# A change to a kernel

A Trainium2 kernel in raw Bass. Each change is traced through the code before it is run; then its result is given, and at the end why.

## The inputs

From the reference program:

~~~python
D_MODEL = 1024
BATCH = 1
SEQ = 256
DEPTH = 2
MLA_HEADS = 8
MLA_NOPE = 64
MLA_ROPE = 32
MLA_V = 64
Q_LORA = 384
KV_LORA = 256
DSA_HEADS = 8
DSA_HEAD_DIM = 64
IDX_HEADS = 8
IDX_DIM = 32
TOPK_MAX = 256
D_FF = 2816
N_EXPERTS = 8
TOP_K = 2
D_FF_EXPERT = 3584
ROPE_THETA = 10000.0
Q_BLOCK = 128
NORM_EPS = 1e-5
MAX_POS_OFFSET = 1024
ALPHA = (2 * DEPTH) ** 0.25
BETA = (8 * DEPTH) ** -0.25
N_DENSE = (DEPTH + 1) // 2
N_MOE = DEPTH // 2
IN_SIZES = (
    Q_LORA,
    KV_LORA,
    MLA_ROPE,
    DSA_HEADS * DSA_HEAD_DIM,
    DSA_HEADS * DSA_HEAD_DIM,
    DSA_HEADS * DSA_HEAD_DIM,
    IDX_HEADS * IDX_DIM,
    IDX_DIM,
    IDX_HEADS,
    2 * D_MODEL,
)
D_IN = sum(IN_SIZES)
kernel_name = "hybrid_mla_dsa_deepnorm_moe"
_drawn_inputs = setup_inputs
def setup_inputs(seed: int = 0) -> dict:
    key = jax.random.key(seed)
    ks = jax.random.split(key, 24)
    def nrm(k, shape, fan_in, s=1.0):
        return jax.random.normal(k, shape, jnp.float32) * (s * fan_in ** -0.5)
    def gain(k, shape):
        return 1.0 + 0.01 * jax.random.normal(k, shape, jnp.float32)
    x = jax.random.normal(ks[0], (BATCH, SEQ, D_MODEL), jnp.float32)
    offset = jax.random.randint(ks[1], (BATCH, 1), 0, MAX_POS_OFFSET, dtype=jnp.int32)
    positions = offset + jnp.arange(SEQ, dtype=jnp.int32)[None, :]
    return {
        "x": x,
        "positions": positions,
        "w_in": nrm(ks[2], (DEPTH, D_MODEL, D_IN), D_MODEL),
        "mla_q_norm": gain(ks[3], (DEPTH, Q_LORA)),
        "w_uq": nrm(ks[4], (DEPTH, Q_LORA, MLA_HEADS * (MLA_NOPE + MLA_ROPE)), Q_LORA),
        "mla_kv_norm": gain(ks[5], (DEPTH, KV_LORA)),
        "w_ukv": nrm(ks[6], (DEPTH, KV_LORA, MLA_HEADS * (MLA_NOPE + MLA_V)), KV_LORA),
        "w_o_mla": nrm(ks[7], (DEPTH, MLA_HEADS * MLA_V, D_MODEL), MLA_HEADS * MLA_V, BETA),
        "w_o_dsa": nrm(ks[8], (DEPTH, DSA_HEADS * DSA_HEAD_DIM, D_MODEL), DSA_HEADS * DSA_HEAD_DIM, BETA),
        "w_out": nrm(ks[9], (DEPTH, D_MODEL, D_MODEL), D_MODEL, BETA),
        "ln1_g": gain(ks[10], (DEPTH, D_MODEL)),
        "ln1_b": 0.01 * jax.random.normal(ks[11], (DEPTH, D_MODEL), jnp.float32),
        "ln2_g": gain(ks[12], (DEPTH, D_MODEL)),
        "ln2_b": 0.01 * jax.random.normal(ks[13], (DEPTH, D_MODEL), jnp.float32),
        "dense_w1": nrm(ks[14], (N_DENSE, D_MODEL, D_FF), D_MODEL),
        "dense_w3": nrm(ks[15], (N_DENSE, D_MODEL, D_FF), D_MODEL),
        "dense_w2": nrm(ks[16], (N_DENSE, D_FF, D_MODEL), D_FF, BETA),
        "moe_router": nrm(ks[17], (N_MOE, D_MODEL, N_EXPERTS), D_MODEL),
        "moe_w1": nrm(ks[18], (N_MOE, N_EXPERTS, D_MODEL, D_FF_EXPERT), D_MODEL),
        "moe_w3": nrm(ks[19], (N_MOE, N_EXPERTS, D_MODEL, D_FF_EXPERT), D_MODEL),
        "moe_w2": nrm(ks[20], (N_MOE, N_EXPERTS, D_FF_EXPERT, D_MODEL), D_FF_EXPERT, BETA),
    }
def setup_inputs(seed=0):
    import zlib
    import numpy as np
    out = dict(_drawn_inputs(seed))
    spreads = {}
    factors = {'mla_q_norm': 8.0, 'mla_kv_norm': 8.0, 'ln1_g': 2.971, 'ln2_g': 2.952, 'ln2_b': 3.467}
    for name, (base, spread) in spreads.items():
        noise = np.random.default_rng([zlib.crc32(name.encode()), seed]).standard_normal(out[name].shape)
        drawn = base * np.exp(spread * noise) if base else spread * noise
        out[name] = __import__('jax').numpy.asarray(drawn.astype(out[name].dtype))
    for name, factor in factors.items():
        out[name] = (out[name] * factor).astype(out[name].dtype)
    return out
~~~

## The kernel

This version passes the check below. Parts that the changes do not touch are left out, as marked.

~~~python
from contextlib import ExitStack
import concourse.bass as bass
from concourse import mybir
ALU = mybir.AluOpType
ACT = mybir.ActivationFunctionType
F32 = mybir.dt.float32
F32R = mybir.dt.float32r
I32 = mybir.dt.int32
AX_X = mybir.AxisListType.X
P = 128
D = 1024
SEQ = 256
T = SEQ // P
DEPTH = 2
KD = D // P
HEADS = 8
NOPE, ROPE, VDIM = 64, 32, 64
QK = NOPE + ROPE
Q_LORA, KV_LORA = 384, 256
DH = 64
IDX_HEADS, IDX_DIM = 8, 32
N_SEL = min(256, SEQ // 4)
D_FF = 2816
EXPERTS = 8
D_FFE = 3584
EPS = 1e-5
ALPHA = (2 * DEPTH) ** 0.25
# ... lines 28 to 36 left out
C_IW = C_IK + IDX_DIM
C_GA = C_IW + IDX_HEADS
C_GB = C_GA + D
D_IN = C_GB + D
W = 512
CHUNKS = [(c, min(W, D_IN - c)) for c in range(0, D_IN, W)]
NCH = len(CHUNKS)
DENSE = [(c, min(W, D_FF - c)) for c in range(0, D_FF, W)]
NG = D_FFE // W
CAP = P
# ... lines 47 to 52 stand in the diff
TWO_PI = 6.283185307179586
# ... lines 54 to 57 left out
NF = RQ + RD
UNIT = 4 * W
RAW = 7
SPLIT = 3
HEAD, REST = 0, 1
DG = len(DENSE)
PER_DENSE = 6 * DG
def ffn_units(groups):
    units = []
    for g in range(groups):
        units += [("w1", g, 0), ("w1", g, 1), ("w3", g, 0), ("w3", g, 1)]
        if g:
            units += [("w2", g - 1, 0), ("w2", g - 1, 1)]
# ... lines 71 to 77 stand in the diff
JOB = ffn_units(NG)
# ... lines 79 to 89 left out
def build(nc, a, out):
    ctx = ExitStack()
    with ctx:
        def sb(name, shape, dt=F32):
            return ctx.enter_context(nc.sbuf_tensor(name, shape, dt))
        def sem(name):
            return ctx.enter_context(nc.semaphore(name))
# ... lines 97 to 111 left out
        xT = put("xT", [P, 2, KD, SEQ], r_xT, F32R)
        qm = put("qm", [P, T, HEADS * QK], r_xT)
        r_proj = region(T * D_IN * 4)
        proj = put("proj", [P, T, D_IN], r_proj)
# ... lines 116 to 136 left out
        oT = put("oT", [P, 2, 2, 4, SEQ], r_qT, F32R)
        relu = put("relu", [P, 4, 384], r_kT)
        lnp = put("lnp", [P, 2, D], r_kT)
# ... lines 140 to 149 left out
        hT = put("hT", [P, 2, 4, SEQ], r_proj + 8192, F32R)
        xeT = put("xeT", [P, 2, KD, CAP], r_proj + 16384, F32R)
        y = put("y", [P, T, D], r_proj + 24576)
        oe = put("oe", [P, D], r_dT)
        pick = put("pick", [P, T, CAP], r_km)
        comb_at = put("comb_at", [P, T, CAP], r_km + 1024)
        combT = put("combT", [P, SEQ], r_km + 2048)
        slot_no = put("slot_no", [P, 2 * CAP], r_km + 3072)
        before = put("before", [P, P], r_km + 4096)
        ones = put("ones", [P, P], r_km + 4608)
        wr = put("wr", [P, KD * EXPERTS], r_km + 5120)
        wrs = put("wrs", [P, 2, KD * EXPERTS], r_km + 5376, F32R)
# ... lines 162 to 172 left out
        stat = fixed("stat", [P, T, 2, 6])
        mv = fixed("mv", [P, T, 2])
        rstd = fixed("rstd", [P, T, 2])
# ... lines 176 to 181 left out
        jobs = fixed("jobs", [1, 32], I32)
        assert where[0] <= nc.sbuf_usable_end
        bank = [ctx.enter_context(nc.psum_tensor(f"bank{i}", [P, W], F32)) for i in range(8)]
# ... lines 185 to 191 stand in the diff
        sin_in, trig_done, tables = sem("sin_in_ready"), sem("trig_done"), sem("rope_tables_ready")
        proj_mm, proj_ev = sem("proj_mm"), sem("proj_evacuated")
        idx_roped, dsa_roped, kr_roped, qm_roped = (sem(n) for n in ("idx_roped", "dsa_roped", "kr_roped", "qm_roped"))
        idx_tr, idx_ev, dots_mm, relu_ev, scored, selected = (
            sem(n) for n in ("idx_turned", "idx_evacuated", "dots_mm", "relu_ready", "head_scored", "keys_selected"))
# ... lines 197 to 203 left out
        o_tr, oT_ev, y_mm, merged, m_tr, m_ev, out_mm = (
            sem(n) for n in ("heads_turned", "heads_evacuated", "branches_mm", "merged", "merged_turned", "merged_evacuated", "out_mm"))
        ln_var, ln_rstd, ln_done, x_tr, x_ev = (sem(n) for n in ("ln_variance", "ln_rstd", "ln_done", "x_turned", "x_evacuated"))
        w1_mm, w3_mm, silu_ev, hid_ev, h_tr, h_ev, w2_mm = (
            sem(n) for n in ("w1_mm", "w3_mm", "silu_ready", "hidden_ready", "hidden_turned", "hidden_evacuated", "w2_mm"))
# ... lines 209 to 211 left out
        gat_mm, gat_ev, comb_tr, comb_ev, oe_ev, sc_mm, y_add = (
            sem(n) for n in ("gather_mm", "gather_evacuated", "combine_turned", "combine_evacuated", "expert_out_ready", "scatter_mm", "y_added"))
# ... lines 214 to 272 left out
        def make_rest(dve, n):
            _, k, cols = source(STREAM[n])
            dve.wait_ge(heads_made, n + 1)
            dve.tensor_tensor(split[:, n % SPLIT, REST, 0:k * cols], raw[:, n % RAW, 0:k * cols],
                              split[:, n % SPLIT, HEAD, 0:k * cols].bitcast(F32), ALU.subtract).then_inc(rests_made, 1)
        def job_head(act, j, m):
            n = FIRST + m
            act.wait_ge(landed[n % RAW], j * (16 * PER_JOB // RAW) + 16 * (n // RAW + 1))
            if m < SPLIT:
                act.wait_ge(*used_up(STREAM[n - SPLIT]))
            act.wait_ge(*job_used_up(j, m - SPLIT))
            act.copy(split[:, n % SPLIT, HEAD, :], raw[:, n % RAW, :]).then_inc(heads_made, 1)
        def job_rest(dve, j, m):
            n = FIRST + m
            dve.wait_ge(heads_made, PER_JOB * j + (n + 1))
            dve.tensor_tensor(split[:, n % SPLIT, REST, :], raw[:, n % RAW, :],
                              split[:, n % SPLIT, HEAD, :].bitcast(F32), ALU.subtract).then_inc(rests_made, 1)
        block = ctx.enter_context(nc.Block())
        def crowded_experts(eng, body):
            many = eng.value_load(jobs[0:1, 2 * EXPERTS:2 * EXPERTS + 1], min_val=0, max_val=4)
            with eng.If(many > 0):
                with eng.Fori(0, EXPERTS) as e:
                    crowded = eng.value_load(jobs[0:1, bass.ds(e, 1)], min_val=0, max_val=1)
# ... lines 296 to 301 stand in the diff
            for n, unit in enumerate(STREAM):
                if n >= RAW:
                    sp.wait_ge(rests_made, n - RAW + 1)
                src, k, cols = source(unit)
                sp.dma_start(as_weights(raw[:, n % RAW, :], k, cols), src).then_inc(landed[n % RAW], 16)
            def expert_stream(j, e):
                for m, (kind, g, half) in enumerate(JOB):
                    n = FIRST + m
                    w = a["moe_" + kind][0][e]
                    src = by_k(w, half * W, W, 4 * g, 4) if kind == "w2" else by_k(w, g * W, W, 4 * half, 4)
                    sp.wait_ge(rests_made, PER_JOB * j + (n - RAW + 1))
                    sp.dma_start(as_weights(raw[:, n % RAW, :], 4, W), src).then_inc(landed[n % RAW], 16)
            with sp.Fori(0, EXPERTS) as e:
# ... lines 315 to 323 stand in the diff
            pool.memset(ones[:, :], 1.0).then_inc(slot_ids, 1)
            pool.wait_ge(slot_ids, 2)
            pool.affine_select(out=before[:, :], in_=ones[:, :], compare_op=ALU.is_gt, fill=0.0,
                               base=0, pattern=[[1, P]], channel_multiplier=-1).then_inc(slot_ids, 1)
            pool.iota(slot_no[:, :], pattern=[[1, 2 * CAP]], base=0, channel_multiplier=0,
                      allow_small_or_imprecise_dtypes=True).then_inc(slot_ids, 1)
            pool.wait_ge(slot_ids, 4)
            pool.wait_ge(routed, 1)
            def one_hots(j, e, half):
                ids = slot_no[:, half * CAP:(half + 1) * CAP]
                pool.wait_ge(comb_put, j + CREDIT)
# ... lines 335 to 337 left out
                pool.wait_ge(gat_mm, 2 * j + CREDIT)
# ... lines 339 to 352 left out
        def _(pool):
            n = [0]
            def step(ins):
                n[0] += 1
                ins.then_inc(pool_step, 1)
                pool.wait_ge(pool_step, n[0])
# ... lines 359 to 367 left out
            for l in range(DEPTH):
                for t in range(T):
                    k = T * l + t + 1
                    pool.wait_ge(ms_ready, k)
                    pool.tensor_tensor(rms[:, t, 2:4], rms[:, t, 0:2], expo[:, :].to_broadcast([P, 2]), ALU.pow).then_inc(rms_ready, 1)
                for s in range(2):
                    if l == 1 and s == 1:
                        pool_experts(pool)
                    for t in range(T):
                        k = T * (2 * l + s) + t + 1
                        pool.wait_ge(ln_var, k)
                        pool.tensor_tensor(rstd[:, t, 1:2], rstd[:, t, 0:1], expo[:, :], ALU.pow).then_inc(ln_rstd, 1)
        def load_ln(act, l, s):
            g, b = (("ln1_g", "ln1_b"), ("ln2_g", "ln2_b"))[s]
# ... lines 382 to 392 stand in the diff
                for t in range(T):
# ... lines 394 to 398 left out
            def turned(g):
                k = DENSE[g][1] // P
                for t in range(T):
                    act.wait_ge(h_tr, T * g + t + 1)
                    act.copy(hT[:, HEAD, 0:k, t * P:(t + 1) * P], blocks(bank[2 * t], k)).then_inc(h_ev, 1)
            for m, (kind, g, half) in enumerate(ffn_units(DG)):
                if (kind, half) == ("w1", 1):
                    silus(g)
                if (kind, half) == ("w2", 1) and g + 1 < DG:
                    turned(g + 1)
# ... lines 409 to 430 stand in the diff
                        act.wait_ge(w1_mm, NG * j + (T * DG + g + 1))
                        act.wait_ge(hid_ev, NG * j + (T * DG + max(g - 1, 0)))
                        act.activation(silu[:, g % 2, :], bank[2 * (g % 2)][:, :], ACT.Silu).then_inc(silu_ev, 1)
                    if m + SPLIT < PER_JOB:
                        job_head(act, j, m + SPLIT)
                    if up_end and g:
                        turned(g - 1)
                    if (kind, g, half) == ("w2", 1, 1):
# ... lines 439 to 456 stand in the diff
            act.dma_start(invf[:, :], a["inv_freq"].partition_broadcast(P)).then_inc(small_in, 16)
            for l in range(DEPTH):
# ... lines 459 to 470 left out
            for l in range(DEPTH):
                first = LAYER * l
                def head(m):
                    if first + m < FIRST:
                        make_head(act, first + m)
# ... lines 476 to 571 left out
                for m in range(2):
# ... lines 573 to 587 stand in the diff
                    act_dense(act)
                    turned_x(2)
                else:
# ... lines 591 to 597 stand in the diff
                    k = T * g + t + 1
                    dve.wait_ge(silu_ev, k)
                    dve.wait_ge(w3_mm, k)
                    if g:
                        dve.wait_ge(h_tr, k - T)
                    dve.tensor_tensor(hid[:, t, 0:n], silu[:, t, 0:n], bank[1 + 2 * t][:, 0:n], ALU.mult).then_inc(hid_ev, 1)
            def turned(g):
                k = DENSE[g][1] // P
                for t in range(T):
                    dve.wait_ge(h_ev, T * g + t + 1)
                    rest_of(dve, [hT[:, i, 0:k, t * P:(t + 1) * P] for i in (HEAD, REST)], blocks(bank[2 * t], k), h_rest)
            for m, (kind, g, half) in enumerate(ffn_units(DG)):
                if (kind, half) == ("w3", 1):
                    hidden(g)
                if (kind, half) == ("w2", 1) and g + 1 < DG:
# ... lines 613 to 628 stand in the diff
                dve.wait_ge(route_mm, t + 1)
                step(dve.tensor_copy(r_list[:, t, 0:EXPERTS], lg[:, 0:EXPERTS]))
# ... lines 631 to 657 left out
            step(dve.tensor_tensor(jobs[0:1, E:2 * E], s4[:, E:2 * E], over[:, E:2 * E], ALU.subtract))
# ... lines 659 to 670 stand in the diff
                    dve.wait_ge(w3_mm, NG * j + k)
                    dve.wait_ge(h_tr, NG * j + (k - (2 if g else 1)))
# ... lines 673 to 679 stand in the diff
                    if m + SPLIT < PER_JOB:
# ... lines 681 to 698 stand in the diff
            n = [0]
            def step(ins):
                n[0] += 1
                ins.then_inc(dve_step, 1)
                dve.wait_ge(dve_step, n[0])
# ... lines 704 to 729 left out
            def rope(v, t, heads, d, tab, done=None):
# ... lines 731 to 739 left out
                    step(ins)
# ... lines 741 to 775 stand in the diff
            dve.wait_ge(consts, 1)
            for l in range(DEPTH):
                first = LAYER * l
                def rest(m):
                    if first + m < FIRST:
                        make_rest(dve, first + m)
# ... lines 782 to 909 left out
                for m in range(2):
# ... lines 911 to 950 stand in the diff
            return pe.matmul(out_, act_[HEAD], w[REST], start=False, stop=last)
        def split_ready(pe, n):
            pe.wait_ge(rests_made, n + 1)
        def x_at(k, t):
# ... lines 955 to 961 stand in the diff
                split_ready(pe, n)
                return halves(n, *source(u)[1:])
            def chunk(c, half):
                n = CHUNKS[c][1]
# ... lines 966 to 971 stand in the diff
                        ins = product(pe, bank[k % 4][:, 0:n], x_at(4 * half + i, t), cols(w, i),
# ... lines 973 to 975 left out
                if not half:
                    ins.then_inc(half_mm, 1)
# ... lines 978 to 1088 left out
            for m in range(2):
                for t in range(T):
                    pe.wait_ge(o_ev, 4 * l + 2 * m + t + 1)
                    for k in range(4):
# ... lines 1093 to 1124 stand in the diff
                    for i in range(DENSE[g][1] // P):
                        ins = tp(bank[2 * t][:, i * P:(i + 1) * P], hid[:, t, i * P:(i + 1) * P])
                    ins.then_inc(h_tr, 1)
            for m, (kind, g, half) in enumerate(ffn_units(DG)):
# ... lines 1129 to 1132 left out
                if kind == "w2":
                    pe.wait_ge(h_rest, T * (g + 1))
                    for t in range(T):
# ... lines 1136 to 1147 stand in the diff
                            ins = product(pe, bank[2 * t + b][:, 0:n_hid], x_at(4 * half + i, t), cols(w, i),
# ... lines 1149 to 1151 left out
                    if not half:
# ... lines 1153 to 1162 stand in the diff
            pe.wait_ge(chosen, 1)
# ... lines 1164 to 1167 left out
            pe.matmul(b[:, E:2 * E], before[:, :], r_sel[:, 1, :], start=False, stop=True)
# ... lines 1169 to 1175 stand in the diff
                pe.wait_ge(comb_ev, j + CREDIT)
                for h in range(2):
                    for i in range(4):
                        for t in range(T):
# ... lines 1180 to 1185 stand in the diff
                    pe.wait_ge(h_rest, NG * j + (g0 + g))
# ... lines 1187 to 1189 left out
                for m, (kind, g, half) in enumerate(JOB):
                    n = FIRST + m
                    w = halves(n, 4, W)
# ... lines 1193 to 1209 stand in the diff
                        full, first_half, b1 = (w1_mm, w1_half, 0) if kind == "w1" else (w3_mm, w3_half, 1)
# ... lines 1211 to 1216 left out
                    if (kind, g, half) == ("w2", 1, 1):
                        pe.wait_ge(comb_put, j + (1 + CREDIT))
# ... lines 1219 to 1265 stand in the diff
    import numpy as np
# ... lines 1267 to 1280 left out
~~~

## The check

Each version is built for the chip and then run in the instruction-level simulator with its race detector on. The run must end, and the outputs must be finite and agree with the reference within bounds. A version can fail by a data race, a semaphore race, a deadlock, NaN or inf, wrong values, a read of memory that it has not written, or a refusal by the build. The simulator fills memory that was never written with NaN and refuses most reads of bytes that still belong to an earlier tile.

## Change 1, to the kernel above

~~~diff
--- before.py
+++ after.py
@@ -47,6 +47,7 @@
 MASKED = -1e30
 TAKEN = -3e38
 FLOOR = -3.2e38
+SCATTER = ((2, 3), (1, 4))
 CREDIT = 1
 UNUSED = 3e38
 ROUND = 1.5 * 2 ** 23
@@ -71,7 +72,7 @@
     return units + [("w2", groups - 1, 0), ("w2", groups - 1, 1)]
 def mixer_units(l):
     return ([("in", l, c, k) for c in range(NCH) for k in range(2)] + [("uq", l, 0), ("uq", l, 1), ("ukv", l)]
-            + [(w, l, h) for h in range(2) for w in ("oa", "ob")] + [("out", l, h, k) for h in range(2) for k in range(2)])
+            + [(w, l, h) for h in range(2) for w in ("oa", "ob")] + [("out", l, h, k) for k in range(2) for h in range(2)])
 MIXER = len(mixer_units(0))
 LAYER = MIXER + PER_DENSE
 STREAM = mixer_units(0) + ffn_units(DG) + mixer_units(1)
@@ -185,7 +186,7 @@
         landed = [sem(f"landed{i}") for i in range(RAW)]
         heads_made, rests_made = sem("unit_heads_made"), sem("unit_rests_made")
         x_in, small_in, router_in, lnp_in, out_done = (sem(n) for n in ("x_in", "small_in", "router_in", "lnp_in", "out_done"))
-        half_mm, ya_mm, w1_half, w3_half = (sem(n) for n in ("first_halves_mm", "mla_branch_mm", "w1_first_half_mm", "w3_first_half_mm"))
+        half_mm, w2_tile, ya_mm, w1_half, w3_half = (sem(n) for n in ("first_halves_mm", "w2_first_tile_mm", "mla_branch_mm", "w1_first_half_mm", "w3_first_half_mm"))
         c_rest, o_rest, m_rest, x_rest, h_rest, gat_rest, wr_ready = (
             sem(n) for n in ("latents_rest", "heads_rest", "merged_rest", "x_rest", "hidden_rest", "gathered_rest", "router_split"))
         consts = sem("consts_ready")
@@ -296,6 +297,12 @@
                     with eng.If(crowded > 0):
                         rank = eng.value_load(jobs[0:1, bass.ds(e + EXPERTS, 1)], min_val=0, max_val=4)
                         body(rank + EXPERTS, e)
+            return many
+        def all_jobs(eng, job):
+            job(0, True)
+            with eng.Fori(1, EXPERTS) as e:
+                job(e, False)
+            return crowded_experts(eng, lambda j, e: job(j, False))
         @block.sync
         def _(sp):
             sp.dma_start(x[:, :, :], a["x"][0].rearrange("(t p) d -> p t d", p=P)).then_inc(x_in, 16)
@@ -315,9 +322,10 @@
                 expert_stream(e, e)
             sp.wait_ge(routed, 1)
             crowded_experts(sp, expert_stream)
-            sp.wait_ge(ln_done, 2 * DEPTH)
-            sp.dma_start(out[0].rearrange("(t p) d -> p t d", p=P), x[:, :, :]).then_inc(out_done, 16)
-            sp.wait_ge(out_done, 16)
+            for t in range(T):
+                sp.wait_ge(ln_done, T * (2 * DEPTH - 1) + t + 1)
+                sp.dma_start(out[0, t * P:(t + 1) * P, :], x[:, t, :]).then_inc(out_done, 16)
+            sp.wait_ge(out_done, T * 16)
         def pool_experts(pool):
             pool.wait_ge(merged, 4 * DEPTH)
             pool.memset(r_list[:, :, EXPERTS:16], UNUSED).then_inc(slot_ids, 1)
@@ -382,11 +390,13 @@
             if s == 0:
                 act.wait_ge(y_mm, 4 * (l + 1))
             else:
-                act.wait_ge(ln_done, 2 * l + 1)
+                act.wait_ge(ln_done, T * (2 * l + 1))
             act.dma_start(lnp[:, 0, :], a[g][l:l + 1, :].partition_broadcast(P)).then_inc(lnp_in, 16)
             act.dma_start(lnp[:, 1, :], a[b][l:l + 1, :].partition_broadcast(P)).then_inc(lnp_in, 16)
         def blocks(b, k):
             return b[:, 0:k * P].rearrange("p (k s) -> p k s", k=k)
+        def slots_of(g):
+            return slice(g % 2 * CAP, (g % 2 + 1) * CAP)
         def act_dense(act):
             def silus(g):
                 n = DENSE[g][1]
@@ -409,22 +419,30 @@
                 if (kind, g, half) == ("w3", 0, 1):
                     turned(0)
                 make_head(act, MIXER + m + SPLIT)
-        def act_experts(act):
+        def router_weights(act):
             act.wait_ge(slot_ids, 4)
             act.dma_start(wr[:, :].rearrange("p (k e) -> p k e", k=KD), a["moe_router"][0].rearrange("(k p) e -> p k e", p=P)).then_inc(router_in, 16)
             act.wait_ge(router_in, 16)
             act.copy(wrs[:, HEAD, :], wr[:, :]).then_inc(wr_ready, 1)
+        def act_experts(act):
             act.wait_ge(chosen, 1)
             act.activation(r_exp, r_exp, ACT.Exp).then_inc(exp_done, 1)
-            def job(j):
+            def expert_out(j, h):
+                act.wait_ge(w2_mm, 2 * NG * j + (2 * (DG + NG) - 1 + h))
+                act.wait_ge(sc_mm, 4 * j + CREDIT)
+                act.copy(oe[:, h * W:(h + 1) * W], bank[4 + h][:, :]).then_inc(oe_ev, 1)
+            def job(j, is_first):
                 def turned(g):
                     act.wait_ge(h_tr, NG * j + (T * DG + g + 1))
-                    act.copy(hT[:, HEAD, :, 0:CAP], blocks(bank[6], 4)).then_inc(h_ev, 1)
-                for m in range(SPLIT):
-                    job_head(act, j, m)
+                    act.copy(hT[:, HEAD, :, slots_of(g)], blocks(bank[6], 4)).then_inc(h_ev, 1)
+                for h in range(2):
+                    job_head(act, j, h)
+                    if not is_first:
+                        expert_out(j - 1, h)
                 for h in range(2):
                     act.wait_ge(gat_mm, 2 * j + (h + 1 + CREDIT))
                     act.copy(xeT[:, HEAD, 4 * h:4 * h + 4, :], blocks(bank[6 + h], 4)).then_inc(gat_ev, 1)
+                job_head(act, j, 2)
                 for m, (kind, g, half) in enumerate(JOB):
                     up_end = (kind, half) == ("w1", 1)
                     if up_end:
@@ -439,18 +457,13 @@
                         act.wait_ge(comb_tr, j + (1 + CREDIT))
                         act.wait_ge(sc_mm, 4 * j + CREDIT)
                         act.copy(combT[:, :], bank[7][:, 0:SEQ]).then_inc(comb_ev, 1)
-                    if (kind, g, half) == ("w2", NG - 2, 1):
+                    if (kind, g, half) == ("w2", NG - 2, 0):
                         turned(NG - 1)
-                act.wait_ge(w2_mm, 2 * NG * j + 2 * (DG + NG) - 1)
-                act.wait_ge(sc_mm, 4 * j + CREDIT)
-                act.copy(oe[:, 0:W], bank[4][:, :]).then_inc(oe_ev, 1)
-                act.wait_ge(w2_mm, 2 * NG * j + 2 * (DG + NG))
-                act.copy(oe[:, W:D], bank[5][:, :]).then_inc(oe_ev, 1)
             act.sem_inc(comb_ev, CREDIT)
             act.sem_inc(oe_ev, CREDIT)
-            with act.Fori(0, EXPERTS) as e:
-                job(e)
-            crowded_experts(act, lambda j, e: job(j))
+            extra = all_jobs(act, job)
+            for h in range(2):
+                expert_out(extra + (EXPERTS - 1), h)
         @block.scalar
         def _(act):
             act.dma_start(posi[:, :], a["positions"].rearrange("o (t p) -> p (o t)", p=P), allow_slow_non_contiguous=True).then_inc(small_in, 16)
@@ -573,15 +586,20 @@
                     for t in range(T):
                         act.wait_ge(o_tr, 4 * l + 2 * m + t + 1)
                         act.copy(oT[:, HEAD, m, :, t * P:(t + 1) * P], blocks(bank[2 * m + t], 4)).then_inc(oT_ev, 1)
-                for m in range(21, 25):
+                def turned_merged(h):
+                    for t in range(T):
+                        act.wait_ge(m_tr, 4 * l + 2 * h + t + 1)
+                        act.copy(xT[:, HEAD, 4 * h:4 * h + 4, t * P:(t + 1) * P], blocks(bank[4 * (1 - h) + t], 4)).then_inc(m_ev, 1)
+                for m in range(21, 29):
                     head(m + SPLIT)
-                load_ln(act, l, 0)
-                for t in range(T):
-                    for h in range(2):
-                        act.wait_ge(m_tr, 4 * l + 2 * t + h + 1)
-                        act.copy(xT[:, HEAD, 4 * h:4 * h + 4, t * P:(t + 1) * P], blocks(bank[2 * t + h], 4)).then_inc(m_ev, 1)
-                for m in range(25, 29):
-                    head(m + SPLIT)
+                    if m == 23:
+                        turned_merged(0)
+                    if m == 24:
+                        load_ln(act, l, 0)
+                    if m == 25:
+                        turned_merged(1)
+                if l == 1:
+                    router_weights(act)
                 turned_x(2 * l + 1)
                 load_ln(act, l, 1)
                 if l == 0:
@@ -591,7 +609,7 @@
                     act_experts(act)
         def rest_of(dve, dst, src, done):
             return dve.tensor_tensor(dst[REST], src, dst[HEAD].bitcast(F32), ALU.subtract).then_inc(done, 1)
-        def dve_dense(dve, step):
+        def dve_dense(dve, step, layer_norm, first_half_stats, add_residual):
             def hidden(g):
                 n = DENSE[g][1]
                 for t in range(T):
@@ -613,16 +631,16 @@
                     turned(g + 1)
                 if (kind, g, half) == ("w3", 0, 1):
                     turned(0)
+                if m == PER_DENSE - 2:
+                    dve.wait_ge(w2_mm, 2 * DG - 1)
+                    first_half_stats(lambda t: add_residual(t, 0, 4 + 2 * t))
                 if m < PER_DENSE - 1:
                     make_rest(dve, MIXER + m + SPLIT)
-            dve.wait_ge(w2_mm, 2 * DG)
-            for t in range(T):
-                for h in range(2):
-                    step(dve.scalar_tensor_tensor(out=x[:, t, h * W:(h + 1) * W], in0=x[:, t, h * W:(h + 1) * W], scalar=ALPHA,
-                                                  in1=bank[4 + 2 * t + h][:, :], op0=ALU.mult, op1=ALU.add))
+            def second_half(t):
+                dve.wait_ge(*((w2_mm, 2 * DG) if t else (w2_tile, 2 * DG)))
+                add_residual(t, 1, 5 + 2 * t)
+            layer_norm(1, x, second_half, 2)
         def dve_experts(dve, step):
-            dve.wait_ge(wr_ready, 1)
-            dve.tensor_tensor(wrs[:, REST, :], wr[:, :], wrs[:, HEAD, :].bitcast(F32), ALU.subtract).then_inc(wr_ready, 1)
             dve.wait_ge(slot_ids, 4)
             for t in range(T):
                 lg = bank[6 + t]
@@ -659,12 +677,21 @@
             dve.tensor_copy(jobs[0:1, 2 * E:2 * E + 1], s4[:, 2 * E - 1:2 * E]).then_inc(routed, 1)
             for t in range(T):
                 step(dve.tensor_scalar(y[:, t, :], x[:, t, :], ALPHA, None, ALU.mult))
-            def job(j):
-                for m in range(SPLIT):
+            def add_up(j):
+                for h in range(2):
+                    for t in range(T):
+                        dve.wait_ge(sc_mm, 4 * j + (2 * h + t + 1 + CREDIT))
+                        dve.tensor_tensor(y[:, t, h * W:(h + 1) * W], y[:, t, h * W:(h + 1) * W], bank[SCATTER[h][t]][:, :], ALU.add).then_inc(y_add, 1)
+            def job(j, is_first):
+                for m in range(2):
                     job_rest(dve, j, m)
                 for h in range(2):
                     dve.wait_ge(gat_ev, 2 * j + (h + 1))
                     rest_of(dve, [xeT[:, i, 4 * h:4 * h + 4, :] for i in (HEAD, REST)], blocks(bank[6 + h], 4), gat_rest)
+                if not is_first:
+                    dve.wait_ge(y_add, 4 * j - 4 + CREDIT)
+                    add_up(j - 1)
+                job_rest(dve, j, 2)
                 def hidden(g):
                     k = T * DG + g + 1
                     dve.wait_ge(silu_ev, NG * j + k)
@@ -673,7 +700,7 @@
                     dve.tensor_tensor(hid[:, g % 2, :], silu[:, g % 2, :], bank[1 + 2 * (g % 2)][:, :], ALU.mult).then_inc(hid_ev, 1)
                 def turned(g):
                     dve.wait_ge(h_ev, NG * j + (T * DG + g + 1))
-                    rest_of(dve, [hT[:, i, :, 0:CAP] for i in (HEAD, REST)], blocks(bank[6], 4), h_rest)
+                    rest_of(dve, [hT[:, i, :, slots_of(g)] for i in (HEAD, REST)], blocks(bank[6], 4), h_rest)
                 for m, (kind, g, half) in enumerate(JOB):
                     if (kind, half) == ("w3", 1):
                         hidden(g)
@@ -681,18 +708,11 @@
                         job_rest(dve, j, m + SPLIT)
                     if (kind, half) == ("w1", 1) and g:
                         turned(g - 1)
-                    if (kind, g, half) == ("w2", NG - 2, 1):
+                    if (kind, g, half) == ("w2", NG - 2, 0):
                         turned(NG - 1)
-                dve.wait_ge(y_add, 4 * j + CREDIT)
-                for h in range(2):
-                    for t in range(T):
-                        dve.wait_ge(sc_mm, 4 * j + (2 * h + t + 1 + CREDIT))
-                        dve.tensor_tensor(y[:, t, h * W:(h + 1) * W], y[:, t, h * W:(h + 1) * W], bank[2 * t + h][:, :], ALU.add).then_inc(y_add, 1)
             dve.sem_inc(y_add, CREDIT)
-            with dve.Fori(0, EXPERTS) as e:
-                job(e)
-            crowded_experts(dve, lambda j, e: job(j))
-            extra = dve.value_load(jobs[0:1, 2 * EXPERTS:2 * EXPERTS + 1], min_val=0, max_val=4)
+            extra = all_jobs(dve, job)
+            add_up(extra + (EXPERTS - 1))
             dve.wait_ge(y_add, 4 * extra + (4 * EXPERTS + CREDIT))
         @block.vector
         def _(dve):
@@ -741,35 +761,51 @@
                 else:
                     ins.then_inc(done[0], 1)
                     dve.wait_ge(done[0], done[1])
-            def rest_x(k):
-                for t in range(T):
-                    for h in range(2):
-                        dve.wait_ge(x_ev, 4 * k + 2 * t + h + 1)
-                        rest_of(dve, [xT[:, i, 4 * h:4 * h + 4, t * P:(t + 1) * P] for i in (HEAD, REST)], blocks(bank[2 * t + h], 4), x_rest)
+            def rest_x(k, t, h):
+                dve.wait_ge(x_ev, 4 * k + 2 * t + h + 1)
+                rest_of(dve, [xT[:, i, 4 * h:4 * h + 4, t * P:(t + 1) * P] for i in (HEAD, REST)], blocks(bank[2 * t + h], 4), x_rest)
+            def add_residual(t, h, b):
+                step(dve.scalar_tensor_tensor(out=x[:, t, h * W:(h + 1) * W], in0=x[:, t, h * W:(h + 1) * W], scalar=ALPHA,
+                                              in1=bank[b][:, :], op0=ALU.mult, op1=ALU.add))
             def heads_of(v, heads):
                 return v.rearrange("p (h d) -> p h d", h=heads)
-            def layer_norm(k, src, while_power=()):
-                for t in range(T):
-                    for h in range(2):
-                        ins = dve.bn_stats(stat[:, t, h, :], src[:, t, h * W:(h + 1) * W])
-                    step(ins)
+            def half_stats(src, t, h):
+                step(dve.bn_stats(stat[:, t, h, :], src[:, t, h * W:(h + 1) * W]))
+            def first_half_stats(add, src=x):
+                for t in range(T):
+                    add(t)
+                    half_stats(src, t, 0)
+            def layer_norm(k, src, second_half, turned=None):
+                def statistics(t):
+                    second_half(t)
+                    half_stats(src, t, 1)
                     step(dve.bn_aggr(mv[:, t, :], stat[:, t, :, :].rearrange("p a b -> p (a b)")))
                     dve.tensor_scalar(rstd[:, t, 0:1], mv[:, t, 1:2], EPS, None, ALU.add).then_inc(ln_var, 1)
-                for unit in while_power:
-                    make_rest(dve, unit)
-                for t in range(T):
+                def centre(t):
+                    dve.wait_ge(lnp_in, 32 * (k + 1))
+                    step(dve.scalar_tensor_tensor(out=x[:, t, :], in0=src[:, t, :], scalar=mv[:, t, 0:1], in1=lnp[:, 0, :],
+                                                  op0=ALU.subtract, op1=ALU.mult))
+                def scale(t):
                     dve.wait_ge(ln_rstd, T * k + t + 1)
-                    step(dve.tensor_scalar(x[:, t, :], src[:, t, :], mv[:, t, 0:1], rstd[:, t, 1:2], ALU.subtract, ALU.mult))
-                    dve.wait_ge(lnp_in, 32 * (k + 1))
-                    step(dve.tensor_tensor(x[:, t, :], x[:, t, :], lnp[:, 0, :], ALU.mult))
-                    ins = dve.tensor_tensor(x[:, t, :], x[:, t, :], lnp[:, 1, :], ALU.add)
-                    if t == T - 1:
-                        ins.then_inc(ln_done, 1)
-                        dve.wait_ge(ln_done, k + 1)
-                    else:
-                        step(ins)
+                    dve.scalar_tensor_tensor(out=x[:, t, :], in0=x[:, t, :], scalar=rstd[:, t, 1:2], in1=lnp[:, 1, :],
+                                             op0=ALU.mult, op1=ALU.add).then_inc(ln_done, 1)
+                statistics(0)
+                centre(0)
+                scale(0)
+                statistics(1)
+                if turned is not None:
+                    rest_x(turned, 0, 0)
+                centre(1)
+                if turned is not None:
+                    rest_x(turned, 0, 1)
+                scale(1)
+                if turned is not None:
+                    rest_x(turned, 1, 0)
+                    rest_x(turned, 1, 1)
             make_rest(dve, 0)
-            rest_x(0)
+            for t in range(T):
+                for h in range(2):
+                    rest_x(0, t, h)
             for unit in range(1, SPLIT):
                 make_rest(dve, unit)
             angles()
@@ -911,40 +947,45 @@
                     for t in range(T):
                         dve.wait_ge(oT_ev, 4 * l + 2 * m + t + 1)
                         rest_of(dve, [oT[:, i, m, :, t * P:(t + 1) * P] for i in (HEAD, REST)], blocks(bank[2 * m + t], 4), o_rest)
-                for h in range(2):
-                    rest(21 + 2 * h + SPLIT)
-                    rest(22 + 2 * h + SPLIT)
+                def merge(h):
                     for t in range(T):
                         ga, gb = proj[:, t, C_GA + h * W:C_GA + (h + 1) * W], proj[:, t, C_GB + h * W:C_GB + (h + 1) * W]
                         dve.wait_ge(y_mm, 4 * l + 2 * h + t + 1)
                         dve.tensor_tensor(ga, ga, bank[4 * (1 - h) + t][:, :], ALU.mult)
                         step(dve.tensor_tensor(gb, gb, bank[4 * (1 - h) + 2 + t][:, :], ALU.mult))
                         dve.tensor_tensor(ga, ga, gb, ALU.add).then_inc(merged, 1)
-                for t in range(T):
-                    for h in range(2):
-                        dve.wait_ge(m_ev, 4 * l + 2 * t + h + 1)
-                        rest_of(dve, [xT[:, i, 4 * h:4 * h + 4, t * P:(t + 1) * P] for i in (HEAD, REST)], blocks(bank[2 * t + h], 4), m_rest)
-                for h in range(2):
-                    if h == 0:
-                        rest(25 + SPLIT)
-                    for t in range(T):
-                        dve.wait_ge(out_mm, 4 * l + 2 * h + t + 1)
-                        step(dve.scalar_tensor_tensor(out=x[:, t, h * W:(h + 1) * W], in0=x[:, t, h * W:(h + 1) * W], scalar=ALPHA,
-                                                      in1=bank[4 + 2 * h + t][:, :], op0=ALU.mult, op1=ALU.add))
-                    if h == 0:
-                        rest(26 + SPLIT)
+                def merged_rest(h):
+                    for t in range(T):
+                        dve.wait_ge(m_ev, 4 * l + 2 * h + t + 1)
+                        rest_of(dve, [xT[:, i, 4 * h:4 * h + 4, t * P:(t + 1) * P] for i in (HEAD, REST)], blocks(bank[4 * (1 - h) + t], 4), m_rest)
+                def out_half(t, h):
+                    dve.wait_ge(out_mm, 4 * l + 2 * h + t + 1)
+                    add_residual(t, h, 4 + 2 * (1 - h) + t)
+                for m in range(21, 28):
+                    if m == 22:
+                        merge(0)
+                    if m == 24:
+                        merge(1)
+                    if (l, m) == (1, 26):
+                        dve.wait_ge(wr_ready, 1)
+                        dve.tensor_tensor(wrs[:, REST, :], wr[:, :], wrs[:, HEAD, :].bitcast(F32), ALU.subtract).then_inc(wr_ready, 1)
+                    if m == 27:
+                        first_half_stats(lambda t: out_half(t, 0))
+                    rest(m + SPLIT)
+                    if m == 23:
+                        merged_rest(0)
+                    if m == 25:
+                        merged_rest(1)
                 if l == 0:
-                    layer_norm(0, x, [27 + SPLIT])
-                    rest_x(1)
+                    layer_norm(0, x, lambda t: out_half(t, 1), 1)
                     rest(28 + SPLIT)
-                    dve_dense(dve, step)
-                    layer_norm(1, x, [LAYER + SPLIT - 1])
-                    rest_x(2)
+                    dve_dense(dve, step, layer_norm, first_half_stats, add_residual)
+                    make_rest(dve, LAYER + SPLIT - 1)
                 else:
-                    layer_norm(2, x)
-                    rest_x(3)
+                    layer_norm(2, x, lambda t: out_half(t, 1), 3)
                     dve_experts(dve, step)
-                    layer_norm(3, y)
+                    first_half_stats(lambda t: None, y)
+                    layer_norm(3, y, lambda t: None)
         def product(pe, out_, act_, w, first, last):
             pe.matmul(out_, act_[REST], w[HEAD], start=first, stop=False)
             pe.matmul(out_, act_[HEAD], w[HEAD], start=False, stop=False)
@@ -955,7 +996,7 @@
             return [xT[:, i, k, t * P:(t + 1) * P] for i in (HEAD, REST)]
         def cols(w, k, c0=0, n=None):
             return [v[:, k, c0:(c0 + n if n else None)] for v in w]
-        def pe_mixer(pe, l, tp, turn_x):
+        def pe_mixer(pe, l, tp, fresh_x):
             base = T * NCH * l
             def unit(*u):
                 n = number(u)
@@ -966,6 +1007,8 @@
                 w = unit("in", l, c, half)
                 for t in range(T):
                     k = T * c + t
+                    if c == 0 and half == 0:
+                        fresh_x(2 * l, t)
                     if k >= 4 and half == 0:
                         pe.wait_ge(proj_ev, base + k - 3)
                     for i in range(4):
@@ -1093,32 +1136,45 @@
                         ins = tp(bank[2 * m + t][:, k * P:(k + 1) * P], o_tok[m][t][:, k * P:(k + 1) * P])
                     ins.then_inc(o_tr, 1)
             pe.wait_ge(o_rest, 4 * (l + 1))
-            for h in range(2):
-                for m, name in enumerate(("oa", "ob")):
-                    w = unit(name, l, h)
-                    for t in range(T):
-                        for i in range(4):
-                            ins = product(pe, bank[4 * (1 - h) + 2 * m + t][:, :], [oT[:, s_, m, i, t * P:(t + 1) * P] for s_ in (HEAD, REST)],
-                                          cols(w, i), i == 0, i == 3)
-                        if m:
-                            ins.then_inc(y_mm, 1)
-                    if m == 0:
-                        ins.then_inc(ya_mm, 1)
-            pe.wait_ge(merged, 4 * (l + 1))
-            turn_x(m_tr, lambda t, i: proj[:, t, C_GA + i * P:C_GA + (i + 1) * P])
-            pe.wait_ge(m_rest, 4 * (l + 1))
-            for h in range(2):
-                for half in range(2):
-                    w = unit("out", l, h, half)
-                    for t in range(T):
-                        for i in range(4):
-                            ins = product(pe, bank[4 + 2 * h + t][:, :], x_at(4 * half + i, t), cols(w, i),
-                                          half == 0 and i == 0, half == 1 and i == 3)
-                        if half:
-                            ins.then_inc(out_mm, 1)
-                    if not half:
-                        ins.then_inc(half_mm, 1)
-        def pe_dense(pe, tp):
+            def branch(name, m, h):
+                w = unit(name, l, h)
+                for t in range(T):
+                    for i in range(4):
+                        ins = product(pe, bank[4 * (1 - h) + 2 * m + t][:, :], [oT[:, s_, m, i, t * P:(t + 1) * P] for s_ in (HEAD, REST)],
+                                      cols(w, i), i == 0, i == 3)
+                    if m:
+                        ins.then_inc(y_mm, 1)
+                if m == 0:
+                    ins.then_inc(ya_mm, 1)
+            def turn_merged(h):
+                for t in range(T):
+                    pe.wait_ge(merged, 4 * l + 2 * h + t + 1)
+                    for i in range(4):
+                        ins = tp(bank[4 * (1 - h) + t][:, i * P:(i + 1) * P], proj[:, t, C_GA + h * W + i * P:C_GA + h * W + (i + 1) * P])
+                    ins.then_inc(m_tr, 1)
+            def out_projection(h, half):
+                w = unit("out", l, h, half)
+                for t in range(T):
+                    for i in range(4):
+                        ins = product(pe, bank[4 + 2 * (1 - h) + t][:, :], x_at(4 * half + i, t), cols(w, i),
+                                      half == 0 and i == 0, half == 1 and i == 3)
+                    if half:
+                        ins.then_inc(out_mm, 1)
+                if not half:
+                    ins.then_inc(half_mm, 1)
+            branch("oa", 0, 0)
+            branch("ob", 1, 0)
+            branch("oa", 0, 1)
+            turn_merged(0)
+            branch("ob", 1, 1)
+            pe.wait_ge(m_rest, 4 * l + 2)
+            out_projection(0, 0)
+            turn_merged(1)
+            out_projection(1, 0)
+            pe.wait_ge(m_rest, 4 * l + 4)
+            out_projection(0, 1)
+            out_projection(1, 1)
+        def pe_dense(pe, tp, fresh_x):
             def turn(g):
                 for t in range(T):
                     pe.wait_ge(hid_ev, T * g + t + 1)
@@ -1136,12 +1192,14 @@
                         for i in range(n_hid // P):
                             ins = product(pe, bank[4 + 2 * t + half][:, :], [hT[:, s_, i, t * P:(t + 1) * P] for s_ in (HEAD, REST)],
                                           cols(w, i), g == 0 and i == 0, g == DG - 1 and i == n_hid // P - 1)
-                    ins.then_inc(w2_mm, 1)
+                        ins.then_inc(w2_mm if t else w2_tile, 1)
                     if half == 1 and g + 1 < DG:
                         turn(g + 1)
                 else:
                     full, first_half, b = (w1_mm, w1_half, 0) if kind == "w1" else (w3_mm, w3_half, 1)
                     for t in range(T):
+                        if m == 0:
+                            fresh_x(1, t)
                         if g and kind == "w1" and half == 0:
                             pe.wait_ge(h_rest, T * (g - 1) + t + 1)
                         for i in range(4):
@@ -1153,10 +1211,11 @@
                         ins.then_inc(first_half, 1)
                     if (kind, g, half) == ("w3", 0, 1):
                         turn(0)
-        def pe_experts(pe, tp):
+        def pe_experts(pe, tp, fresh_x):
             pe.wait_ge(wr_ready, 2)
             w = [wrs[:, i, :].rearrange("p (k e) -> p k e", k=KD) for i in (HEAD, REST)]
             for t in range(T):
+                fresh_x(3, t)
                 for i in range(KD):
                     ins = product(pe, bank[6 + t][:, 0:EXPERTS], x_at(i, t), cols(w, i), i == 0, i == KD - 1)
                 ins.then_inc(route_mm, 1)
@@ -1169,7 +1228,14 @@
             pe.matmul(b[:, 2 * E:3 * E], ones[:, :], r_sel[:, 0, :], start=True, stop=False)
             pe.matmul(b[:, 2 * E:3 * E], ones[:, :], r_sel[:, 1, :], start=False, stop=True).then_inc(pos_mm, 1)
             pe.wait_ge(routed, 1)
-            def job(j):
+            def scatter(j):
+                pe.wait_ge(comb_ev, j + (1 + CREDIT))
+                for h in range(2):
+                    pe.wait_ge(oe_ev, 2 * j + (h + 1 + CREDIT))
+                    for t in range(T):
+                        pe.matmul(bank[SCATTER[h][t]][:, :], combT[:, t * P:(t + 1) * P], oe[:, h * W:(h + 1) * W],
+                                  start=True, stop=True).then_inc(sc_mm, 1)
+            def job(j, is_first):
                 g0 = T * DG
                 pe.wait_ge(pick_put, j + 1)
                 pe.wait_ge(h_rest, NG * j + g0)
@@ -1180,6 +1246,8 @@
                             ins = pe.matmul(bank[6 + h][:, i * P:(i + 1) * P], x[:, t, (4 * h + i) * P:(4 * h + i + 1) * P],
                                             pick[:, t, :], start=(t == 0), stop=(t == T - 1))
                     ins.then_inc(gat_mm, 1)
+                if not is_first:
+                    scatter(j - 1)
                 pe.wait_ge(gat_rest, 2 * j + 2)
                 def turn(g):
                     pe.wait_ge(hid_ev, NG * j + (g0 + g + 1))
@@ -1193,17 +1261,15 @@
                     if kind == "w2":
                         if half == 0:
                             pe.wait_ge(h_rest, NG * j + (g0 + g + 1))
-                            if g == 0:
-                                pe.wait_ge(oe_ev, 2 * j + CREDIT)
                     elif half == 0:
-                        if g < 2:
+                        if (kind, g) == ("w3", 0):
                             pe.wait_ge(y_add, 4 * j + CREDIT)
-                        else:
+                        elif g >= 2:
                             pe.wait_ge(hid_ev, NG * j + (g0 + g - 1))
                     pe.wait_ge(rests_made, PER_JOB * j + (n + 1))
                     if kind == "w2":
                         for i in range(4):
-                            ins = product(pe, bank[4 + half][:, :], [hT[:, s_, i, 0:CAP] for s_ in (HEAD, REST)], cols(w, i),
+                            ins = product(pe, bank[4 + half][:, :], [hT[:, s_, i, slots_of(g)] for s_ in (HEAD, REST)], cols(w, i),
                                           g == 0 and i == 0, g == NG - 1 and i == 3)
                         ins.then_inc(w2_mm, 1)
                     else:
@@ -1219,47 +1285,32 @@
                         for t in range(T):
                             ins = tp(bank[7][:, t * P:(t + 1) * P], comb_at[:, t, :])
                         ins.then_inc(comb_tr, 1)
-                    if (kind, g, half) == ("w2", NG - 2, 1):
+                    if (kind, g, half) == ("w2", NG - 2, 0):
                         turn(NG - 1)
-                pe.wait_ge(comb_ev, j + (1 + CREDIT))
-                for h in range(2):
-                    pe.wait_ge(oe_ev, 2 * j + (h + 1 + CREDIT))
-                    for t in range(T):
-                        pe.matmul(bank[2 * t + h][:, :], combT[:, t * P:(t + 1) * P], oe[:, h * W:(h + 1) * W],
-                                  start=True, stop=True).then_inc(sc_mm, 1)
             for ready in (gat_mm, comb_tr, sc_mm):
                 pe.sem_inc(ready, CREDIT)
-            with pe.Fori(0, EXPERTS) as e:
-                job(e)
-            crowded_experts(pe, lambda j, e: job(j))
+            extra = all_jobs(pe, job)
+            scatter(extra + (EXPERTS - 1))
         @block.tensor
         def _(pe):
             def tp(dst, src):
                 return pe.transpose(dst, src, ident[:, :])
-            def turn_x(k, src):
-                for t in range(T):
-                    for h in range(2):
-                        for i in range(4):
-                            ins = tp(bank[2 * t + h][:, i * P:(i + 1) * P], src(t, 4 * h + i))
-                        ins.then_inc(k, 1)
-            def x_block(t, i):
-                return x[:, t, i * P:(i + 1) * P]
+            def fresh_x(k, t):
+                if k:
+                    pe.wait_ge(ln_done, T * (k - 1) + t + 1)
+                for h in range(2):
+                    for i in range(4):
+                        ins = tp(bank[2 * t + h][:, i * P:(i + 1) * P], x[:, t, (4 * h + i) * P:(4 * h + i + 1) * P])
+                    ins.then_inc(x_tr, 1)
+                pe.wait_ge(x_rest, 4 * k + 2 * (t + 1))
             pe.wait_ge(consts, 1)
             pe.wait_ge(x_in, 16)
-            turn_x(x_tr, x_block)
-            pe.wait_ge(x_rest, 4)
             for l in range(DEPTH):
-                pe_mixer(pe, l, tp, turn_x)
-                pe.wait_ge(ln_done, 2 * l + 1)
-                turn_x(x_tr, x_block)
-                pe.wait_ge(x_rest, 4 * (2 * l + 2))
+                pe_mixer(pe, l, tp, fresh_x)
                 if l == 0:
-                    pe_dense(pe, tp)
-                    pe.wait_ge(ln_done, 2)
-                    turn_x(x_tr, x_block)
-                    pe.wait_ge(x_rest, 12)
+                    pe_dense(pe, tp, fresh_x)
                 else:
-                    pe_experts(pe, tp)
+                    pe_experts(pe, tp, fresh_x)
 _INS = ["x", "positions", "w_in", "mla_q_norm", "w_uq", "mla_kv_norm", "w_ukv", "w_o_mla", "w_o_dsa", "w_out",
         "ln1_g", "ln1_b", "ln2_g", "ln2_b", "dense_w1", "dense_w3", "dense_w2", "moe_router", "moe_w1", "moe_w3", "moe_w2"]
 def kernel(**inputs):
~~~

### Trace

1. The diff, hunk by hunk.
- Constants: `SCATTER` bank pairs; the `out` units reordered to half outer, h inner.
- Semaphores: `w2_tile` added.
- `all_jobs`: job 0 peeled, then `Fori(1, EXPERTS)`.
- Sync: output stored per t on `ln_done`, which now counts T per norm.
- ACT: `load_ln` threshold; `slots_of`; `router_weights` split out of `act_experts`; `expert_out` delayed by one job; mixer loop over m = 21..28 with `turned_merged`; `router_weights` called at l == 1 before `turned_x(3)`.
- DVE: dense tail; `add_up` delayed; `layer_norm` rewritten (`stat`, `mv`, `rstd`, `x`, `ln_var`, `ln_done`); `rest_x` per (t, h); mixer tail with `merge`, `merged_rest`, `out_half`, and the `wr_ready` wait moved to (l, m) = (1, 26).
- PE: `fresh_x` replaces `turn_x`; `branch`, `turn_merged`, `out_projection`; scatter moved after the next gather; hT slots alternate.
- Pool: no line changes.

2. Unit numbers. D_IN is 384+256+32+1536+256+32+8+2048 = 4552, so NCH = 9 and the `in` units are 0..17, uq 18 and 19, ukv 20, oa/ob 21..24, out 25..28, MIXER = 29. The new order gives 25 = (h0,k0), 26 = (h1,k0), 27 = (h0,k1), 28 = (h1,k1). PE calls `out_projection(0,0)`, `(1,0)`, `(0,1)`, `(1,1)`, the same order. `used_up` is left out; `half_mm` and `out_mm` still rise in order of h.

3. Mixer banks. Does an early `turn_merged` overwrite unread sums? `branch` uses banks 4,5,6,7 for h=0 and 0,1,2,3 for h=1. `turn_merged(0)` writes banks 4 and 5, each behind `pe.wait_ge(merged, 4 * l + 2 * h + t + 1)`. `out_projection(0, ...)` uses 6 and 7, which `merge(0)` had finished reading by merged 4l+2. `out_projection(1, 0)` uses 4 and 5, behind `pe.wait_ge(m_rest, 4 * l + 2)`. `turn_merged(1)` uses 0 and 1, behind merged 4l+3 and 4l+4. The bank indices in ACT and DVE match.

4. Mixer order at l = 0.
- DVE: rest 24; merge(0), needing y_mm 2; rest 25; rest 26; merged_rest(0); merge(1); rest 27; rest 28; merged_rest(1); rest 29; first-half stats; rest 30.
- ACT: head 26 needs unit 23 used, which PE reaches before `turn_merged(0)`. Head 27 needs unit 24. Head 28 needs unit 25, which needs m_rest 2, already made.
- `load_ln` waits y_mm 4, met after `branch("ob", 1, 1)`.

Every wait in layer 0's tail has an earlier producer.

5. xT early write: `turned_merged(0)` writes xT over `qm`'s region. It waits m_tr, which PE raises after the `o_tr` transposes and three branches. PE's earlier reads in that region are therefore behind it, and oT is in `r_qT`.

6. `layer_norm` same-engine reads. `half_stats`, `bn_aggr` and `centre` each go through `step`, so `mv`, `stat` and x are complete before their readers. `scale(t)` waits `ln_rstd` T*k+t+1, from Pool. `rest_x(1, 0, 0)` waits x_ev 5, from ACT's `turned_x(1)`, from `fresh_x(1, 0)`, which waits ln_done 1 from `scale(0)`. No cycle: `statistics(1)` between them needs only out_mm 4.

7. Dense. DG = 6, PER_DENSE = 36. `w2_mm` rises once per unit (t=1), as before, and `w2_tile` once per unit (t=0), reaching 12 = 2*DG. At m = 34 DVE waits w2_mm 11, the unit (w2,5,0), whose rest was made at m = 31. The unit for m = 35 had its rest at m = 32. Then `layer_norm(1, ...)` runs, and `make_rest(LAYER + 2)` follows. PE in layer 1 needs units LAYER and LAYER+1 first, whose rests were made at m = 33 and m = 34. Ordered.

8. The moved router weights at l = 1. Who lets ACT pass `act.wait_ge(slot_ids, 4)`? The printed increments of `slot_ids` are all in `pool_experts`: r_list memset (1), ones (2), affine_select (3), iota (4). Pool's own `pool.wait_ge(slot_ids, 2)` and `(slot_ids, 4)` fit exactly these four.

9. When does Pool reach `pool_experts`? Its loop is `for s in range(2): if l == 1 and s == 1: pool_experts(pool)`, followed by `for t in range(T): ... pool.wait_ge(ln_var, k)`. For l=1, s=0, k = 2*(2*1+0)+t+1, so 5 and then 6. Only after both waits does s become 1. The `merged` 8 wait at the head of `pool_experts` is weaker than this and comes later.

10. Who brings ln_var to 5? DVE's `statistics(t)` is the one printed increment. Norms 0 and 1 give 4, and value 5 comes from `statistics(0)` of `layer_norm(2, x, lambda t: out_half(t, 1), 3)`. That call follows the loop `for m in range(21, 28)`.

11. At (l, m) = (1, 26) that loop holds `dve.wait_ge(wr_ready, 1)`. The first `wr_ready` increment is ACT's `act.copy(wrs[:, HEAD, :], wr[:, :])` in `router_weights`, behind `act.wait_ge(slot_ids, 4)` and the router DMA. The chain is DVE at m=26 → wr_ready 1 → ACT → slot_ids 4 → Pool → ln_var 5 → DVE after m=26. Queue order on each engine keeps the later instruction behind the blocked wait.

12. Could something open the cycle? Before the change, the `wr_ready` wait stood in `dve_experts`, after `layer_norm(2, x)`, so ln_var 6 was already reached. The Pool lines are untouched, and no increment from another engine appears in the changed lines. Lines 359 to 367 are left out, but four increments there would break Pool's exact wait values. The cycle stands on every schedule.

13. Remaining places, briefly. The expert section is never reached: PE would block in `fresh_x(3, 0)` on ln_done 5. In it, scatter uses banks 2,3,1,4. w3 g=0 waits y_add before bank 1. w1 g=0 (bank 0) touches no scatter bank, and the w2 products in bank 4 come after that wait. hT halves alternate by g parity. No earlier fault was found there.

14. Weighing. Layer 0 appears ordered throughout. In layer 1 the three-engine cycle is certain and is met before any output is stored. The forecast is a hang with DVE on `wr_ready`, ACT on `slot_ids` and Pool on `ln_var`.

Verdict before the run: it deadlocks (chance of passing: 3 in 100).

### Result

The version deadlocked.

~~~text
DeadlockException: Deadlock detected!
simulate(): machine quiescent with 14 timeline(s) still parked — deadlock:
  Core 0: PL waits for DVE, DVE waits for ACT, ACT waits for PL.
  The program has branches, so an instruction said to be still to come may never run.
  Core 0: PL is stuck at I-945 (TensorTensor, kernel.py:387): ln_variance (Sem173) is 4 and must be >= 5. DVE I-3847 (TensorScalarPtr, kernel.py:783) would add 1, but comes 10 instructions after I-3829, where DVE is stuck; 3 more instructions would add to it.
  Core 0: DVE is stuck at I-
~~~

## Trying a fix

Steps 8 to 11 found this cycle: the message has PL parked at `ln_variance` 4 of 5, whose increment stands behind DVE's stuck I-3829, with DVE waiting for ACT and ACT for PL; its text is cut there. A repair has to raise `slot_ids` to 4 without needing norm 2. Delaying DVE's `wr_ready` wait instead meets PE's `wr_ready` 2 wait before `fresh_x(3, 0)`.

~~~diff
--- before.py
+++ after.py
@@ -327,5 +327,5 @@
                 sp.dma_start(out[0, t * P:(t + 1) * P, :], x[:, t, :]).then_inc(out_done, 16)
             sp.wait_ge(out_done, T * 16)
-        def pool_experts(pool):
+        def pool_setup(pool):
             pool.wait_ge(merged, 4 * DEPTH)
             pool.memset(r_list[:, :, EXPERTS:16], UNUSED).then_inc(slot_ids, 1)
@@ -337,4 +337,5 @@
                       allow_small_or_imprecise_dtypes=True).then_inc(slot_ids, 1)
             pool.wait_ge(slot_ids, 4)
+        def pool_experts(pool):
             pool.wait_ge(routed, 1)
             def one_hots(j, e, half):
@@ -380,4 +381,6 @@
                     pool.tensor_tensor(rms[:, t, 2:4], rms[:, t, 0:2], expo[:, :].to_broadcast([P, 2]), ALU.pow).then_inc(rms_ready, 1)
                 for s in range(2):
+                    if l == 1 and s == 0:
+                        pool_setup(pool)
                     if l == 1 and s == 1:
                         pool_experts(pool)
~~~

Pool's four setup writes now need only `merged` 8, which `merge(1)` supplies at m = 24, before DVE's wait at m = 26, so ACT, DVE and Pool each move on. The writes come earlier, before the out projection ends. The `r_km` tiles should be free after attention, but the place of `r_list` is left out, and a tile there still in use would race. The expert section has not run yet either; its printed counts hold, so a pass is likely. Chance of passing: 82 in 100.

The patched version passed the check.

The pass confirms that the early setup breaks the cycle and that the moved bytes, `r_list` included, are free there in the simulator; that they would be was a guess, as it rested on left-out lines. It cures the fault and gives up nothing the change set out to do; the patched version was not run on a chip. "need only `merged` 8" is too narrow: in Pool's queue `ms_ready` 4 and `ln_var` 4 come first. "Delaying" meets PE's wait only from norm 2's first `rest_x` call on; between `statistics(1)` and that call it would also do, so "has to raise `slot_ids` to 4 without needing norm 2" is too strict.

## Why change 1 failed

The deciding rule comes from the code and the message: each engine's later instructions stay behind its blocked wait, so a wait whose producer chain returns to them cannot be met.

In the kernel before the change, the `wr_ready` wait stood in `dve_experts`, after the norm had raised `ln_var` to 6.

A chip would hang too (not run): the Trainium skill's page on debugging hangs lists unsatisfiable semaphore waits as a usual cause.

The trace in hindsight. The trace's forecast was right, and steps 9 to 11 decided it.

Step 12 is loose where it says that four more increments in lines 359 to 367 would break "Pool's exact wait values": `pool.wait_ge(slot_ids, 2)` and `pool.wait_ge(slot_ids, 4)` are also met by a larger value. Four earlier increments would not block Pool; they would let both waits pass at once and guard nothing. The reported cycle settles that those lines did not feed ACT.

Step 13 is false where it says that PE would block in `fresh_x(3, 0)` on `ln_done` 5: `pe_experts` has `pe.wait_ge(wr_ready, 2)` before that call, and `wr_ready` never rises in this cycle. The failing run did not reach the expert jobs, so it left that step's bank and slot claims open; the patched version's pass covers them for the simulator.

To carry over. When a wait is moved earlier on one engine, follow its producer chain through every engine, and check that no link sits in program order behind a wait which only the moved wait's own later instructions can meet.
